# A change to a kernel

A Trainium2 kernel in raw Bass. Each change is traced through the code before it is run; then its result is given, and at the end why.

## The inputs

From the reference program:

~~~python
D_MODEL = 1024
BATCH = 1
SEQ = 256
DEPTH = 2
HEAD_DIM = 64
N_DIFF_HEADS = 4
DIFF_V_DIM = 2 * HEAD_DIM
DIFF_QK = N_DIFF_HEADS * 2 * HEAD_DIM
DIFF_WIDTH = N_DIFF_HEADS * DIFF_V_DIM
N_FOX_HEADS = 8
FOX_WIDTH = N_FOX_HEADS * HEAD_DIM
N_BUCKETS = 32
MAX_DISTANCE = 128
Q_BLOCK = 128
N_KEYS = 128
N_EXPERTS = N_KEYS * N_KEYS
PEER_HEADS = 8
PEER_TOPK = 16
PEER_QDIM = 256
PEER_HALF = PEER_QDIM // 2
TOKEN_BLOCK = 128
EPS = 1e-6
IN_SIZES = (DIFF_QK, DIFF_QK, DIFF_WIDTH, FOX_WIDTH, FOX_WIDTH, FOX_WIDTH, N_FOX_HEADS, D_MODEL, D_MODEL)
IN_WIDTH = sum(IN_SIZES)
N_META = 16
BLOCK = 128
MLA_HEADS = 4
Q_LORA = 256
KV_LORA = 256
QK_NOPE = 128
QK_ROPE = 64
QK_HEAD = QK_NOPE + QK_ROPE
V_HEAD = 128
MLA_WIDTH = MLA_HEADS * V_HEAD
RET_HEADS = 4
RET_HEAD = 128
RET_WIDTH = RET_HEADS * RET_HEAD
MIX_WIDTH = MLA_WIDTH + RET_WIDTH
IN_SIZES_2 = (Q_LORA, KV_LORA, QK_ROPE, RET_WIDTH, RET_WIDTH, RET_WIDTH, RET_WIDTH)
N_IN = sum(IN_SIZES_2)
ROPE_BASE = 10000.0
def setup_inputs(seed=0):
    out = dict(first_inputs(seed))
    for name, value in second_inputs(seed + 1).items():
        if name != "x":
            out[name + "_2"] = value
    return out
def setup_inputs(seed=0):
    import zlib
    import numpy as np
    out = dict(_drawn_inputs(seed))
    spreads = {}
    factors = {'norm2_g': 4.837,
     'q_a_norm_g_2': 6.656,
     'kv_a_norm_g_2': 2.85,
     'q_norm_g_2': 6.089,
     'k_norm_g_2': 6.881,
     'mla_out_norm_g_2': 3.222,
     'ret_norm_g_2': 5.749,
     'ret_norm_b_2': 5.63,
     'ffn_norm_g_2': 3.385}
    for name, (base, spread) in spreads.items():
        noise = np.random.default_rng([zlib.crc32(name.encode()), seed]).standard_normal(out[name].shape)
        drawn = base * np.exp(spread * noise) if base else spread * noise
        out[name] = __import__('jax').numpy.asarray(drawn.astype(out[name].dtype))
    for name, factor in factors.items():
        out[name] = (out[name] * factor).astype(out[name].dtype)
    return out
~~~

## The kernel

This version passes the check below. Parts that the changes do not touch are left out, as marked.

~~~python
import math
from contextlib import ExitStack
import numpy as np
import concourse.bass as bass
from concourse import mybir
ALU = mybir.AluOpType
ACT = mybir.ActivationFunctionType
AX = mybir.AxisListType
F32 = mybir.dt.float32
U32 = mybir.dt.uint32
P = 128
D = 1024
KC = D // P
SEQ = 256
META = 16
T2 = SEQ + META
DEPTH = 2
# ... lines 18 to 31 left out
MH = 4
RH = 4
# ... lines 34 to 48 left out
NC1 = 596
C2_N1, C2_N2, C2_QA, C2_KVA, C2_QG, C2_KG, C2_MO, C2_RG, C2_RB, C2_KPE = 0, 8, 16, 18, 20, 22, 24, 28, 32, 36
NC2 = C2_KPE + KC * 64
K_ID, K_FLIP, K_MASK, K_IOTA, K_OH = 0, 128, 256, 512, 562
# ... lines 53 to 58 stand in the diff
NG = len(GROUPS_A)
GA = {n: i for i, n in enumerate(GROUPS_A)}
FREED = {"bc1": ("a_h", KC + 1), "dbc": ("a_y", 1), "fo0": ("a_fo", 1), "fo1": ("a_fo", 2),
         "do0": ("a_do", 1), "do1": ("a_do", 2), "out0": ("a_x", 1), "out1": ("a_x", 2)}
# ... lines 63 to 91 left out
        for part, g in enumerate(turns):
# ... lines 93 to 121 left out
T0 = META + P
LATE = 4
def groups2(t, l):
    return (["st1", "cqA", "cqB", "bc1"] + (["fbc"] if l == 0 else []) + ["kpe", "qnA", "qnB", "sa", "qr", "knA", "knB", "v"]
            + (["vm"] if t == 0 else []) + ["rqA", "sqk", "rqB", "rkA", "rkB", "rv"]
            + (["rvm"] if t == 0 else []) + ["rgA", "rgB", "sm", "mbA", "mbB", "sr", "rbA", "rbB"]
            + [f"out{c}" for c in "ABCD"] + ["g0", "st2", "u0", "bc2"] + [f"{x}{j}" for j in range(1, FC // 2) for x in "gu"]
# ... lines 129 to 135 left out
FREED2 = {"fbc": ("b_f", KC), "kpe": ("b_kp", 1), "bc2": ("b_bc", 1), "rqA": ("b_rot", 1), "rqB": ("b_rot", 2),
          "rkA": ("b_rot", 3), "rkB": ("b_rot", 4),
          "rv": ("b_rv", 1), "rvm": ("b_rv", 2), "rgA": ("b_rg", 1), "rgB": ("b_rg", 2), "mbA": ("b_y", 2), "mbB": ("b_y", 4),
          "rbA": ("b_ty", 2), "rbB": ("b_ty", 4)}
FREED2.update({f"out{c}": ("b_x", i + 1) for i, c in enumerate("ABCD")})
FREED2.update({f"dn{c}": ("b_x", c + 5) for c in range(KC)})
FREED2.update({f"g{j}": ("b_g", j + 1) for j in range(1, FC // 2)})
FREED2.update({f"u{j}": ("b_act", j + 1) for j in range(1, FC // 2)})
FREED2.update({"g0": ("b_raw", 1), "u0": ("b_raw", 2)})
EVACS2 = {(t, l): [n for n in groups2(t, l) if n not in FREED2] for t, l in UNITS2}
S_USES = {0: ["meta", "m0", "m1", "m2", "m3", "r0", "r1", "r2", "r3"], 1: ["m0", "m1", "m2", "m3", "r0", "r1", "r2", "r3"]}
O_USES = ["m0", "m1", "r0", "m2", "r1", "m3", "r2", "r3"]
TURNS2 = {0: ["meta", "m0", "m1", "m2", "m3"], 1: ["m0", "m1", "m2", "m3"]}
def per_unit(name, t, l):
    first, meta = int(l == 0), int(t == 0)
# ... lines 151 to 160 stand in the diff
def group_order():
    units = [[(v, n) for n in groups2(t, l)] for v, (t, l) in enumerate(UNITS2)]
    early, units[2] = units[2][:len(EARLY)], units[2][len(EARLY):]
    for n, k in zip(early, EARLY):
# ... lines 165 to 171 left out
TILE_LAST2 = {t: (["cqB", "v" if t else "vm", "rqB", "rkB", "rv" if t else "rvm", "rgB", "outB", "outD"]
# ... lines 173 to 200 left out
def program(nc, x_in, meta_in, ws, c1_in, c2_in, fin_g, rel, k1_in, k2_in, euv, out):
    with ExitStack() as ctx:
        def sem(name):
            return ctx.enter_context(nc.semaphore(name))
# ... lines 205 to 207 left out
            def sb(name, shape, dt=F32):
                return stack.enter_context(nc.sbuf_tensor(name, shape, dt))
            return sb
        def part(buf, at, *shape):
            n = math.prod(shape)
            v = buf[:, at:at + n]
            names = "abc"[:len(shape)]
            if len(shape) == 1:
                return v
            return v.rearrange(f"p ({' '.join(names)}) -> p {' '.join(names)}",
                               **{k: s for k, s in zip(names, shape)})
# ... lines 219 to 222 left out
            def sb(n, shape, dt=F32):
                used[name] += math.prod(shape[1:])
                return base(n, shape, dt)
            return sb
        sb = tensors(ctx)
# ... lines 228 to 233 left out
        ident = kst[:, K_ID:K_ID + P]
# ... lines 235 to 237 left out
        zeros = eps[:, 2:3].to_broadcast([P, 512])
# ... lines 239 to 267 left out
        sb = region(ctx, "second")
        cols2 = sb("cols2", [P, NC2])
        k2st = sb("k2st", [P, NK2])
        kn0 = [sb(f"kn0_{l}", [P, MH, T0]) for l in range(DEPTH)]
        kr0 = [sb(f"kr0_{l}", [P, MH // 2, T0]) for l in range(DEPTH)]
        rk0 = [sb(f"rk0_{l}", [P, RH, T0]) for l in range(DEPTH)]
        v0, rv0 = ([sb(f"{n}0_{l}", [P, 512]) for l in range(DEPTH)] for n in ("v", "rv"))
        vm, rvm = ([sb(f"{n}m_{l}", [META, 512]) for l in range(DEPTH)] for n in ("v", "rv"))
        hB = sb("hB", [P, KC, T0])
# ... lines 277 to 279 left out
        with ExitStack() as ffn:
            sf = tensors(ffn)
            actT = sf("actT", [P, FC, T0])
            gt = sf("gt", [P, 2, 2, T0])
        cq = sb("cq", [P, 4, T0])
        sqo = cq
        kpg, kro, sqp = sb("kpg", [64, T0]), sb("kro", [64, T0]), sb("sqp", [64, T0])
        rq = sb("rq", [P, RH, T0])
        qn, qr = sb("qn", [P, MH, T0]), sb("qr", [P, MH // 2, T0])
        yT = sb("yT", [P, KC, T0])
        sqc, sqq, sqk, sqm = rq, yT[:, 0:4, :], yT[:, 4:8, :], qn
        soft = sb("soft", [P, 6 * T0 + 4 * P + 2 * T0 + 2 * P])
        bcs = sb("bcs", [P, T0])
        soft0, turned0 = soft[:, 0:6 * T0], soft[:, 6 * T0:]
        sqx = xr = part(soft, 0, KC, T0)
        gs = part(soft, KC * T0, 2, T0)
        nl0, ex0, pr0 = (part(soft0, 2 * T0 * i, 2, T0) for i in range(3))
# ... lines 297 to 302 stand in the diff
            sb("spare", [P, used["first"] - used["second"] + 64])
        cosR, sinR = (k2st[:, c:c + T2] for c in (K2_CR, K2_SR))
        cosM, sinM = (k2st[:, c:c + T2] for c in (K2_CM, K2_SM))
        mask2 = k2st[:, K2_MASK:K2_MASK + T2]
        with ExitStack() as gather_stage:
# ... lines 308 to 312 left out
            sil0, rot0 = part(h2n[:, 0, :], 0, RH, T0), part(h2n[:, 0, :], RH * T0, 2, T0)
            sq2_0 = part(h2n[:, 0, :], 0, KC, P)
# ... lines 315 to 324 left out
            toeplitz = part(row[:, 2, :], 0, DH, 256)
        with ExitStack() as late:
            sb = tensors(late)
            wlate = sb("wlate", [P, LATE, TILE])
            kn1, kr1 = sb("kn1", [P, MH, P]), sb("kr1", [P, MH // 2, P])
            rk1 = sb("rk1", [P, RH, P])
            v1, rv1 = sb("v1", [P, 512]), sb("rv1", [P, 512])
# ... lines 332 to 338 stand in the diff
        PA = [bank("pa0"), bank("pa1")]
        EA = [bank("ea0"), bank("ea1")]
        S = [bank("s0"), bank("s1")]
        PT = bank("ptb")
# ... lines 343 to 349 stand in the diff
        diag_done, e_step, e_gmax, e_idx, e_x = (sem(n) for n in (
            "diag_done", "e_step", "e_gmax", "e_idx", "e_x"))
        w_full = [sem(f"w_full{i}") for i in range(RING + len(EARLY1))]
        late_full = [sem(f"late_full{i}") for i in range(LATE)]
        row_full = [sem(f"row_full{i}") for i in range(ROWS + MORE)]
        x_full, const_full, meta_full, const2_full = (sem(n) for n in ("x_full", "const_full", "meta_full", "const2_full"))
        gain_full, kst_full, x1_full = (sem(n) for n in ("gain_full", "kst_full", "x1_full"))
        first_full, second_full = sem("first_full"), sem("second_full")
        memset_done, setup_dve = sem("memset_done"), sem("setup_dve")
        setup_pe, setup_act = sem("setup_pe"), sem("setup_act")
        head_done, head_query, head_scored, head_keys = (sem(n) for n in ("head_done", "head_query", "head_scored", "head_keys"))
        scratch_out, scratch_in, out_full = sem("scratch_out"), sem("scratch_in"), sem("out_full")
# ... lines 362 to 399 left out
            def wait(self, eng, name, k):
                eng.wait_ge(A[name], self.at(name, k))
            def inc(self, ins, name):
                ins.then_inc(A[name], 1)
            def filled(self, eng, group):
                self.wait(eng, "a_pj", GA[group] + 1)
# ... lines 406 to 410 left out
        class Unit:
            def __init__(self, v):
                self.v = v
                self.t, self.l = UNITS2[v]
                self.T = P if self.t else T0
                self.c = 1 if self.t else 2
                self.main = slice(0, P) if self.t else slice(META, T0)
                self.x = slice(T0, T2) if self.t else slice(0, T0)
                self.xmain = tokens_of(self.t)
                evacs = EVACS2[self.t, self.l]
                self.freed = {**FREED2, **{n: ("b_evac", i + 1) for i, n in enumerate(evacs)}}
                self.made = {}
            def at(self, name, k):
                return BASE[name][self.v] + k
            def wait(self, eng, name, k):
                eng.wait_ge(B[name], self.at(name, k))
            def inc(self, ins, name):
                ins.then_inc(B[name], 1)
                self.made[name] = self.made.get(name, 0) + 1
            def q(self, group):
                return PLACE2[self.v, group]
            def filled(self, eng, group):
                eng.wait_ge(A["a_pj"], UNITS * NG + self.q(group) + 1)
            def evacuated(self, eng, group):
                sem_, k = self.freed[group]
                self.wait(eng, sem_, k)
            def bank(self, group):
                return (PA + EA)[self.q(group) % RING2]
            def squared(self, eng, name):
                self.wait(eng, "b_sq", squares2(self.l).index(name) + 1)
            def rooted(self, eng, name):
                self.wait(eng, "b_r", roots2(self.l).index(name) + 1)
            def s_use(self, name):
                return S_USES[self.t].index(name)
            def check(self, names):
                for n in names:
                    if self.made.get(n, 0) != per_unit(n, self.t, self.l):
                        print("COUNT", self.v, n, self.made.get(n, 0), "declared", per_unit(n, self.t, self.l))
                        assert False, n
# ... lines 450 to 465 left out
        def _(sp):
# ... lines 467 to 470 left out
            for n in range(UNITS * TILES1):
# ... lines 472 to 481 left out
                if n == 8:
                    sp.dma_start(xT[:, :, 0:META], meta_in).then_inc(meta_full, 16)
# ... lines 484 to 498 left out
            for t in range(2):
                for k in range(0, KC, KC // 2):
                    sp.wait_ge(B["b_x"], Unit(2 * t + 1).at("b_x", 4 + k + KC // 2))
# ... lines 502 to 504 left out
        def _(pe):
            def attend(u):
# ... lines 507 to 609 left out
                if u == 0:
                    pe.wait_ge(const_full, 32)
                    pe.matmul(PT[0:DH, 0:384], relb[:], onehot, start=True, stop=True).then_inc(setup_pe, 1)
# ... lines 613 to 726 left out
            def experts():
# ... lines 728 to 754 left out
                pe.wait_ge(B["b_sr"], BASE["b_sr"][2])
# ... lines 756 to 759 left out
            def layer2(v):
# ... lines 761 to 763 left out
                pr, pt, rp = (pr1, pt1, rp1) if t else (pr0, pt0, rp0)
# ... lines 765 to 823 left out
                def s_bank(name):
                    i = U.s_use(name)
                    if v or i >= 2:
                        U.wait(pe, "b_sr", i - 1)
                    return S[(BASE["b_s"][v] + i) % 2]
                def o_part(name):
                    i = O_USES.index(name)
                    if v or i:
                        U.wait(pe, "b_or", i)
                    return O[:, 0:T]
                def pt_free(name):
                    i = TURNS2[t].index(name)
                    if v or i:
                        U.wait(pe, "b_pt", i)
                def meta_scores():
# ... lines 839 to 841 left out
                    for h in (0, 2, 1, 3):
                        o = b[0:META, h * META:(h + 1) * META]
                        if h == 1:
                            U.inc(m, "b_ms")
                            U.wait(pe, "b_ms", 1)
# ... lines 847 to 849 left out
                def meta_turn():
                    if t:
                        return
                    U.wait(pe, "b_mp", 1)
# ... lines 854 to 858 left out
                def scores(h):
                    b = s_bank(f"m{h}")
                    q, r = qn[:, h, main], qr[half(h), h // 2, main]
                    pe.matmul(b[:, 0:T0], q, kn0[l][:, h, 0:T0], start=True, stop=False)
                    m = pe.matmul(b[:, 0:T0], r, kr0[l][half(h), h // 2, 0:T0], start=False, stop=True)
                    if t:
                        pe.matmul(b[:, T0:T2], r, kr1[half(h), h // 2, 0:P], start=True, stop=False)
                        m = pe.matmul(b[:, T0:T2], q, kn1[:, h, 0:P], start=False, stop=True)
                    U.inc(m, "b_s")
                def turn(h):
                    U.wait(pe, "b_p", h + 1)
                    pt_free(f"m{h}")
                    for i, c in enumerate((0, META, T0)[:2 + t]):
                        m = pe.transpose(PT[:, i * P:(i + 1) * P], pr[:, h % 2, c:c + P], ident)
                    U.inc(m, "b_t")
                def values(h):
                    U.wait(pe, "b_pt", TURNS2[t].index(f"m{h}") + 1)
                    o = o_part(f"m{h}")
                    e = slice(h * P, (h + 1) * P)
                    pe.matmul(o[:, main], vm[l][:, e], pt[0:META, h % 2, 0:P], start=True, stop=False)
# ... lines 879 to 881 left out
                    else:
                        m = pe.matmul(o[:, 0:META], vm[l][:, e], msoft[:, 0, h * META:(h + 1) * META], start=True, stop=True)
                    U.inc(m, "b_o")
                def ret_scores(h):
# ... lines 886 to 896 stand in the diff
                    if h == 0:
                        U.wait(pe, "b_rv", per_unit("b_rv", t, l))
# ... lines 899 to 911 stand in the diff
                    for s in range(U.c):
                        for h in range(4):
                            for i, (x, sq_) in enumerate(parts):
                                if s == 0 and h == 0 and sq_:
                                    U.squared(pe, sq_)
                                w = min(P, 512 - at * n)
                                m = pe.matmul(b[:, at * n:at * n + w], rows(x, h, slice(0, x.shape[0]))[s],
# ... lines 919 to 975 left out
                pe.wait_ge(b_cols, 16 * (v + 1))
# ... lines 977 to 1000 left out
                if not t:
                    tokens("vm", wkv, 512, cq[:, 2:4, :], 2, slice(0, META), META)
# ... lines 1003 to 1021 left out
                yield
                if v == DEPTH:
                    pe.wait_ge(e_x, 2 * UNITS)
                if v:
# ... lines 1026 to 1031 stand in the diff
                w = weights(3, KC)
                features("rkA", w, (0, P), hB, KC)
                yield
                U.wait(pe, "b_kr", 2)
# ... lines 1036 to 1048 left out
                if not t:
                    tokens("rvm", w, 0, hB, KC, slice(0, META), META)
# ... lines 1051 to 1084 left out
                for i, b in enumerate(halves):
                    for k in range(MH):
                        if i == 0:
                            U.wait(pe, "b_y", k + 1)
# ... lines 1089 to 1092 left out
                for i, b in enumerate(halves):
                    for k in range(MH, KC):
                        if i == 0:
                            U.wait(pe, "b_y", k + 1)
# ... lines 1097 to 1101 left out
                if not t:
                    features("outA", w, (0, P), yT, KC, P, ("b_y", {k: k + 1 for k in range(KC)}))
# ... lines 1104 to 1114 left out
                features("u0", w, (2 * P, 3 * P), xr, KC)
                spread("bc2", "n2", [(167, 168)])
                yield
                yield
                for j in range(1, FC // 2):
# ... lines 1120 to 1132 stand in the diff
            for _ in window_order(0, attend, experts, layer2):
                pass
        @block.scalar
        def _(act):
            def attend(u):
# ... lines 1138 to 1141 left out
                tx, own = tokens_of(tt), slice(tt * P, (tt + 1) * P)
                def out(name, dst, scale=1.0):
# ... lines 1144 to 1147 left out
                    T.inc(act.activation(dst, src, ACT.Copy, scale=scale), "a_evac")
# ... lines 1149 to 1187 left out
                if u == 0:
                    act.wait_ge(setup_pe, 1)
                    act.activation(gvec, PT[0:DH, 0:384], ACT.Copy).then_inc(setup_act, 1)
# ... lines 1191 to 1246 left out
                if u == 0:
# ... lines 1248 to 1253 left out
                    act.activation(keys[:, 0, 0:2 * P], T.bank("s0")[:, 0:2 * P], ACT.Copy, scale=st[:, 5:6]).then_inc(head_keys, 1)
# ... lines 1255 to 1263 left out
                if u == 0:
                    T.filled(act, "s0")
                    T.inc(act.activation(keys[:, 0, 2 * P:], T.bank("s0")[:, 2 * P:], ACT.Copy, scale=st[:, 5:6]), "a_evac")
# ... lines 1267 to 1281 left out
                queries(3)
                key_scores(2)
                key_scores(3)
                if u == 1:
# ... lines 1286 to 1292 stand in the diff
                act.activation(gexp[:, k % 2], gexp[:, k % 2], ACT.Exp).then_inc(gate_exp, 1)
            def experts():
                for k in range(TURNS_E):
                    for g in range(GROUPS):
# ... lines 1297 to 1306 left out
            def layer2(v):
                U = Unit(v)
                t, l, T, c, main = U.t, U.l, U.T, U.c, U.main
                kn = kn1 if t else kn0[l]
                nl, ex, pt = (nl1, ex1, pt1) if t else (nl0, ex0, pt0)
                n = T2 if t else T0
# ... lines 1313 to 1319 left out
                def deviation(name, k, first=False):
                    U.filled(act, name)
                    b = U.bank(name)
                    if first:
                        U.inc(act.activation(stb[:, 16:17], b[:, k * P:k * P + 1], ACT.Identity, scale=EPS / D, bias=eps[:, 3:4]), "b_m")
                        U.wait(act, "b_m", 1)
# ... lines 1326 to 1329 left out
                    U.inc(act.activation(stb[:, 152 + r.start:152 + r.stop], first_columns(b, r.start, r.stop, P), ACT.Sqrt, scale=1.0 / D, bias=eps[:, 0:1]),
                          "b_evac")
                def exps(h):
                    U.wait(act, "b_l", h + 1)
                    if h >= 2:
                        U.wait(act, "b_p", h - 1)
                    U.inc(act.activation(ex[:, h % 2, 0:n], nl[:, h % 2, 0:n], ACT.Exp, scale=stb[:, 40 + h:41 + h],
                                         bias=stb[:, 122 + h % 2:123 + h % 2], accum_out=stb[:, 126 + h % 2:127 + h % 2]), "b_e")
                def turned(h):
                    U.wait(act, "b_t", TURNS2[t].index(f"m{h}") + 1)
                    if h >= 2:
                        U.wait(act, "b_o", O_USES.index(f"m{h - 2}") + 1)
                    k = (2 + t) * P
                    U.inc(act.activation(pt[:, h % 2, 0:k], PT[:, 0:k], ACT.Copy), "b_pt")
                def outputs(name):
                    i = O_USES.index(name)
                    U.wait(act, "b_o", i + 1)
                    at = int(name[1]) + (RH if name[0] == "r" else 0)
                    U.inc(act.activation(yT[:, at, 0:T], O[:, 0:T], ACT.Copy), "b_or")
                def silu_gate(p):
                    name = f"rg{'AB'[p]}"
                    U.wait(act, "b_rg", p + 1)
# ... lines 1352 to 1357 stand in the diff
                        Unit(v - 1).filled(act, f"u{FC // 2 - 1}")
                for i in range(4):
                    if l:
                        Unit(v - 1).wait(act, "b_x", 4 + 2 * i + 2)
                    square(sqx[:, 2 * i:2 * i + 2, 0:T], xT[:, 2 * i:2 * i + 2, U.x])
                if l == 0:
                    for i in range(KC):
                        m = act.activation((sq2_1 if t else sq2_0)[:, i, :], xT[:, i, U.xmain], ACT.Square, scale=fing[:, i:i + 1])
                        if i % 2:
                            U.inc(m, "b_sq")
# ... lines 1368 to 1371 left out
                for p in range(2):
# ... lines 1373 to 1376 left out
                    if p == 0:
                        act.wait_ge(b_cols, 16 * (v + 1))
                    act.activation(cq[:, 2 * p, 0:T], b[:, 0, :], ACT.Copy, scale=col((C2_QA, C2_KVA)[p]))
# ... lines 1380 to 1428 left out
                if not t:
                    U.wait(act, "b_ml", 1)
# ... lines 1431 to 1433 left out
                if not t:
                    U.wait(act, "b_t", 1)
# ... lines 1436 to 1456 left out
                U.wait(act, "b_or", O_USES.index("m3") + 1)
# ... lines 1458 to 1464 left out
                U.wait(act, "b_or", 8)
# ... lines 1466 to 1471 left out
                U.inc(m, "b_evac")
                yield
                yield
                for i in range(4):
                    U.wait(act, "b_x", i + 1)
# ... lines 1477 to 1482 left out
                U.inc(act.activation(bcs[:, 0:T], U.bank("bc2")[:, 0:T], ACT.Copy), "b_bc")
                yield
                U.wait(act, "b_raw", 1)
                U.inc(act.activation(gt[:, 0, :, 0:T], gs[:, :, 0:T], ACT.Tanh, scale=0.5), "b_gt")
                yield
                for j in range(1, FC // 2):
                    U.filled(act, f"g{j}")
                    if j >= 2:
                        U.wait(act, "b_act", j - 1)
                    U.inc(act.activation(gt[:, j % 2, :, 0:T], two(U.bank(f"g{j}")), ACT.Tanh, scale=0.5), "b_gt")
# ... lines 1493 to 1502 stand in the diff
            act.activation(st[:, 15:16], eps[:, 0:1], ACT.Sqrt)
            for _ in window_order(1, attend, experts, layer2):
                pass
        @block.vector
        def _(dve):
# ... lines 1508 to 1520 left out
            def attend(u):
# ... lines 1522 to 1524 left out
                tx, own = tokens_of(tt), slice(tt * P, (tt + 1) * P)
# ... lines 1526 to 1810 left out
            def layer2(v):
# ... lines 1812 to 1814 left out
                nl, ex, pr, rp = (nl1, ex1, pr1, rp1) if t else (nl0, ex0, pr0, rp0)
# ... lines 1816 to 1820 left out
                def bstep(ins):
                    ins.then_inc(b_step, 1)
                    settled["b"] += 1
                def bsettle():
                    dve.wait_ge(b_step, settled["b"])
# ... lines 1826 to 1843 left out
                def rotate(name, dst, p, k):
                    U.filled(dve, name)
                    b, tmp = two(U.bank(name)), (rot1 if t else rot0)[:, 0:2, 0:T]
                    U.wait(dve, "b_rr" if k > 1 else "b_qr", max(k - 1, 1))
# ... lines 1848 to 1864 left out
                def fold():
                    U.wait(dve, "b_sq", squares2(l).index("qr") + 1)
# ... lines 1867 to 1879 left out
                def s_read(name):
                    i = U.s_use(name)
                    U.wait(dve, "b_s", i + 1)
                    return S[(BASE["b_s"][v] + i) % 2]
                def logits(h):
                    b = s_read(f"m{h}")
                    if h >= 2:
                        U.wait(dve, "b_e", h - 1)
                    U.inc(dve.tensor_tensor_reduce(out=nl[:, h % 2, 0:n], in0=b[:, 0:n], in1=mask2[:, T2 - n:T2], scale=-1.0,
                                                   scalar=BIG, op0=ALU.add, op1=ALU.min,
                                                   accum_out=stb[:, 124 + h % 2:125 + h % 2]), "b_sr")
                    U.wait(dve, "b_sr", U.s_use(f"m{h}") + 1)
                    U.inc(tt_(stb[:, 122 + h % 2:123 + h % 2], stb[:, 124 + h % 2:125 + h % 2], stb[:, 32 + h:33 + h], ALU.mult), "b_l")
                def probs(h):
                    U.wait(dve, "b_e", h + 1)
                    p = h % 2
                    bstep(dve.reciprocal(stb[:, 128 + p:129 + p], stb[:, 126 + p:127 + p]))
                    if h >= 2:
                        U.wait(dve, "b_t", TURNS2[t].index(f"m{h - 2}") + 1)
                    bsettle()
                    U.inc(dve.tensor_scalar(pr[:, p, 0:n], ex[:, p, 0:n], stb[:, 128 + p:129 + p], None, ALU.mult), "b_p")
                def decayed(h):
                    b = s_read(f"r{h}")
                    if h >= 2:
# ... lines 1904 to 1911 stand in the diff
                    U.inc(m, "b_sr")
                heads = lambda x: x.rearrange("p (h k) -> p h k", h=MH)
                wide = lambda x: x.unsqueeze(2).to_broadcast([META, MH, META])
                def meta_logits():
                    if t:
                        return
                    b = heads(s_read("meta")[0:META, 0:MH * META])
                    x = heads(msoft[:, 0, :])
                    U.inc(tt_(x, b, mask2[0:META, T0:T0 + META].unsqueeze(1).to_broadcast([META, MH, META]), ALU.add), "b_sr")
                    U.wait(dve, "b_sr", 1)
                    bstep(tt_(x, x, wide(stb[0:META, 36:40]), ALU.mult))
# ... lines 1923 to 1925 left out
                    U.inc(tt_(x, x, wide(mcol[:, 0, :]), ALU.subtract), "b_ml")
                def meta_probs():
                    if t:
                        return
                    U.wait(dve, "b_me", 1)
# ... lines 1931 to 1936 left out
                def gate_scaled(p):
                    name = f"rg{'AB'[p]}"
                    U.filled(dve, name)
                    U.wait(dve, "b_rr", 4)
                    U.inc(tt_((rot1 if t else rot0)[:, :, 0:T], two(U.bank(name)), each(bcs[:, 0:T], 2), ALU.mult), "b_rg")
                def gated(p):
                    U.wait(dve, "b_rt", p + 1)
# ... lines 1944 to 1948 left out
                if l == 0:
                    dve.wait_ge(b_cols, 16 * (v + 1))
# ... lines 1951 to 1984 left out
                if v == 0:
                    dve.wait_ge(const2_full, 16)
# ... lines 1987 to 1996 left out
                U.inc(turn64(qr[:, :, 0:T], qr[:, :, 0:T], MH // 2, 2), "b_qr")
                yield
                rotate("rqA", rq, 0, 1)
# ... lines 2000 to 2011 left out
                U.wait(dve, "b_sk", 1)
                bstep(dve.reciprocal(stb[:, 74:74 + 4 * c], stb[:, 66:66 + 4 * c]))
                bsettle()
                for s in range(c):
# ... lines 2016 to 2021 stand in the diff
                    tt_(kr[0:64, p, 0:T], kro[:, 0:T], S[p][0:64, 0:T], ALU.mult)
                    U.inc(tt_(kr[64:128, p, 0:T], kro[:, 0:T], S[p][0:64, T:2 * T], ALU.mult), "b_kr")
                for p in range(2):
                    U.wait(dve, "b_ks", p + 3)
                    x = kn[:, 2 * p:2 * p + 2, 0:T]
                    U.inc(stt(x, x, col(C2_KG), two((PT, O)[p]), ALU.mult, ALU.mult), "b_kn")
# ... lines 2028 to 2036 left out
                centered("rv", rv1[:] if t else rv0[l][:], P, 1)
# ... lines 2038 to 2040 left out
                if not t:
                    centered("rvm", rvm[l][:], META, 2)
# ... lines 2043 to 2069 left out
                for h in range(RH):
# ... lines 2071 to 2074 left out
                    U.wait(dve, "b_ty", h + 1)
                    U.inc(stt(x, x, rgb[:, 4 + h:5 + h], sil[:, h, 0:T], ALU.add, ALU.mult), "b_y")
                yield
                for i in range(4):
# ... lines 2079 to 2082 left out
                    U.wait(dve, "b_x", i + 1)
# ... lines 2084 to 2097 left out
                U.wait(dve, "b_bc", 1)
# ... lines 2099 to 2102 left out
                for j in range(FC // 2):
                    g = gt[:, j % 2, :, 0:T]
                    U.wait(dve, "b_gt", j + 1)
                    if j == 0:
# ... lines 2107 to 2109 left out
                        U.wait(dve, "b_g", 1)
                        U.inc(tt_(gs[:, :, 0:T], two(U.bank("u0")), scaled, ALU.mult), "b_raw")
                        U.wait(dve, "b_raw", 2)
                        up = gs[:, :, 0:T]
                    else:
                        U.filled(dve, f"g{j}")
                        U.inc(stt(g, g, 1.0, two(U.bank(f"g{j}")), ALU.add, ALU.mult), "b_g")
                        U.wait(dve, "b_g", j + 1)
                        U.filled(dve, f"u{j}")
                        up = two(U.bank(f"u{j}"))
                    U.inc(tt_(actT[:, 2 * j:2 * j + 2, 0:T], g, up, ALU.mult), "b_act")
                    yield
                for i in range(KC):
                    U.filled(dve, f"dn{i}")
                    x = xT[:, i, U.x]
                    U.inc(stt(x, U.bank(f"dn{i}")[:, 0:T], 0.5, x, ALU.mult, ALU.add), "b_x")
                    if l == 0 and i:
                        if i == 1:
                            dve.wait_ge(b_cols, 16 * (v + 2))
                        U.wait(dve, "b_x", 4 + i)
                        gained(Unit(v + 1), i - 1)
                        if i == KC - 1:
                            U.wait(dve, "b_x", 4 + KC)
# ... lines 2133 to 2139 stand in the diff
            dve.memset(eps[:, 0:1], EPS)
            dve.memset(eps[:, 1:2], 1.0).then_inc(memset_done, 1)
            for _ in window_order(1, attend, experts, layer2):
                pass
# ... lines 2144 to 2162 left out
                    pool.wait_ge(A["a_pj"], GA[LAST_GROUP[tile]] + 1)
# ... lines 2164 to 2199 left out
        tiles.append(padded(np.concatenate([chunks(q, 768), chunks(kv, 1024)], axis=2)))
# ... lines 2201 to 2204 left out
    return np.concatenate(tiles, axis=0)
# ... lines 2206 to 2220 left out
def layout_cols2(a):
    out = np.zeros((DEPTH, P, NC2), np.float32)
    for l in range(DEPTH):
# ... lines 2224 to 2229 left out
        for at, name in ((C2_QG, "q_norm_g_2"), (C2_KG, "k_norm_g_2")):
            o[:, at] = a[name][l][:P]
            o[:, at + 1] = np.tile(a[name][l][P:], 2)
        o[:, C2_KPE:] = a["w_in_2"][l][:, 512:576].reshape(KC, P, 64).transpose(1, 0, 2).reshape(P, KC * 64)
    return out
def constants1():
    k = np.zeros((P, NK1), np.float32)
    p = np.arange(P)
    k[:, K_ID:K_ID + P] = np.eye(P)
    k[:, K_FLIP:K_FLIP + P] = np.eye(P)[::-1]
    causal = np.where(p[:, None] >= p[None, :], 0.0, NEG)
    k[:, K_MASK + P:K_MASK + 2 * P] = causal
    k[:, K_IOTA:K_IOTA + CAND] = np.arange(CAND)
    y = np.arange(384)
    dist = np.maximum(255 - y, 0)
    exact = BUCKETS // 2
    nf = np.maximum(dist, 1).astype(np.float32)
    large = exact + (np.log(nf / exact) / np.float32(math.log(MAX_DIST / exact)) * (BUCKETS - exact)).astype(np.int32)
    bucket = np.where(dist < exact, dist, np.minimum(large, BUCKETS - 1))
# ... lines 2249 to 2258 stand in the diff
    for dim, c, s in ((128, K2_CR, K2_SR), (64, K2_CM, K2_SM)):
        inv = (np.float32(10000.0) ** (-np.arange(0, dim, 2, dtype=np.float32) / dim)).astype(np.float32)
        ang = (pos[None, :] * inv[:, None]).astype(np.float32)
        k[:, c:c + T2] = np.tile(np.cos(ang), (2 * P // dim, 1))
        k[:, s:s + T2] = np.tile(np.concatenate([np.sin(ang), -np.sin(ang)]), (P // dim, 1))
    k[:, K2_MASK:K2_MASK + T2] = np.where((T0 + p)[:, None] >= np.arange(T2)[None, :], 0.0, NEG)
    return k
def kernel(**inputs):
    import concourse.bacc as bacc
    from concourse.bass_utils import run_bass_kernel_spmd
    a = {k: np.asarray(v) for k, v in inputs.items()}
    feed = {
        "x": a["x"][0].T.reshape(KC, P, 2, P).transpose(1, 2, 0, 3),
        "meta": a["meta_tokens_2"].T.reshape(KC, P, META).transpose(1, 0, 2),
# ... lines 2273 to 2279 left out
        "experts": np.concatenate([a["expert_u"], a["expert_v"]], axis=2),
# ... lines 2281 to 2292 left out
~~~

## The check

Each version is built for the chip and then run in the instruction-level simulator with its race detector on. The run must end, and the outputs must be finite and agree with the reference within bounds. A version can fail by a data race, a semaphore race, a deadlock, NaN or inf, wrong values, a read of memory that it has not written, or a refusal by the build. The simulator fills memory that was never written with NaN and refuses most reads of bytes that still belong to an earlier tile.

## Change 1, to the kernel above

~~~diff
--- before.py
+++ after.py
@@ -53,6 +53,7 @@
 NK1 = K_OH + 384
 K2_D, K2_CR, K2_SR, K2_CM, K2_SM, K2_MASK = 0, 1088, 1360, 1632, 1904, 2176
 NK2 = K2_MASK + T2
+K2_XI = NK2
 GROUPS_A = (["st1", "dq", "bc1", "dk", "dv", "fq", "fk", "ff", "fv"] + [f"gate{t}" for t in range(4)]
             + ["dst", "fo0", "dbc", "fo1", "do0", "do1", "out0", "out1", "st2", "wq0", "s0", "hn0", "hn1"]
             + ["wq1", "wq2", "s1", "wq3", "s2", "s3"])
@@ -151,10 +152,10 @@
     return {"b_evac": len(EVACS2[t, l]), "b_sq": len(squares2(l)), "b_r": len(roots2(l)), "b_sk": 1, "b_ks": 4, "b_gq": 1, "b_f": KC * first, "b_m": first, "b_bc": 1, "b_kp": 1, "b_xr": KC, "b_raw": 2,
             "b_h": 2 * KC, "b_rot": 4, "b_rr": 4, "b_kr": 2, "b_hs": 1, "b_fold": 1, "b_ms": meta, "b_kn": 2, "b_qr": 1, "b_rv": 1 + meta, "b_rt": 2, "b_rg": 2, "b_ty": RH,
             "b_y": 8, "b_x": 4 + KC, "b_gt": FC // 2, "b_g": FC // 2, "b_act": FC // 2, "b_s": len(S_USES[t]), "b_sr": len(S_USES[t]),
-            "b_l": MH, "b_e": MH, "b_p": MH, "b_ml": meta, "b_me": meta, "b_mp": meta, "b_t": len(TURNS2[t]),
+            "b_zt": meta, "b_kz": meta, "b_zs": meta, "b_zc": meta, "b_rx": 1 - meta, "b_l": MH, "b_e": MH, "b_p": MH, "b_ml": meta, "b_me": meta, "b_mp": meta, "b_t": len(TURNS2[t]),
             "b_pt": len(TURNS2[t]), "b_o": 8, "b_or": 8}[name]
 PER_UNIT = ["b_evac", "b_sq", "b_r", "b_sk", "b_ks", "b_gq", "b_f", "b_m", "b_bc", "b_kp", "b_xr", "b_raw", "b_h", "b_rot", "b_rr", "b_kr", "b_hs", "b_fold", "b_ms", "b_kn", "b_qr", "b_rv", "b_rt", "b_rg",
-            "b_ty", "b_y", "b_x", "b_gt", "b_g", "b_act", "b_s", "b_sr", "b_l", "b_e", "b_p", "b_ml", "b_me", "b_mp", "b_t", "b_pt",
+            "b_ty", "b_y", "b_x", "b_gt", "b_g", "b_act", "b_s", "b_sr", "b_zt", "b_kz", "b_zs", "b_zc", "b_rx", "b_l", "b_e", "b_p", "b_ml", "b_me", "b_mp", "b_t", "b_pt",
             "b_o", "b_or"]
 BASE = {n: [sum(per_unit(n, t, l) for t, l in UNITS2[:v]) for v in range(len(UNITS2) + 1)] for n in PER_UNIT}
 EARLY = (4,)
@@ -297,6 +298,7 @@
         rot = soft0[:, 0:4 * T0].rearrange("p (h t) -> p h t", h=4)
         pt0, rp0 = part(turned0, 0, 2, 2 * P), part(turned0, 4 * P, 2, T0 + P)
         sqr = part(turned0, 0, MH // 2, T0)
+        kz, kzm = part(soft, 2 * T0, RH, P), part(soft, 2 * T0 + RH * P, RH, P)
         msoft = sb("msoft", [META, 3, MH * META])
         mcol = sb("mcol", [META, 4, MH])
         if used["first"] > used["second"]:
@@ -332,7 +334,8 @@
             nl1, ex1, pr1 = (sb(n, [P, 2, T2]) for n in ("nl1", "ex1", "pr1"))
             late_rows = sb("late_rows", [P, KC * P])
             sil1, rot1, sq2_1 = part(late_rows, 0, RH, P), part(late_rows, RH * P, 2, P), part(late_rows, 0, KC, P)
-            pt1, rp1 = sb("pt1", [P, 2, 3 * P]), sb("rp1", [P, 2, 3 * P])
+            pt1, rp1 = sb("pt1", [P, 2, 3 * P]), sb("rp1", [P, 2, P])
+            xi, rqx = sb("xi", [P, RH, P]), sb("rqx", [P, RH, P])
         early = [row[:, i:i + 2, :].rearrange("p a n -> p (a n)") for i in range(ROWS - 2 * len(EARLY1), ROWS, 2)]
         ring = [wring[:, 0, :], wring[:, 1, :], w3] + early
         expert_rows = [row[:, i, :] for i in range(ROWS)] + [more[:, i, :] for i in range(MORE)]
@@ -343,7 +346,7 @@
         O = bank("ob")
         A = {n: sem(n) for n in PER_TILE}
         B = {n: sem(n) for n in PER_UNIT}
-        b_step, b_cols = sem("b_step"), sem("b_cols")
+        b_step, b_cols, xi_full = sem("b_step"), sem("b_cols"), sem("xi_full")
         a_step, a_lam, a_lexp, a_cols = sem("a_step"), sem("a_lam"), sem("a_lexp"), sem("a_cols")
         u_free, v_free = sem("u_free"), sem("v_free")
         gelu_done, gate_exp, e_acc = sem("gelu_done"), sem("gate_exp"), sem("e_acc")
@@ -886,11 +889,10 @@
                     if h == 0:
                         U.wait(pe, "b_rr", 4)
                     b = s_bank(f"r{h}")
-                    pe.matmul(b[0:META, 0:T], rk0[l][:, h, 0:META], rq[:, h, 0:T], start=True, stop=True)
                     if t:
-                        pe.matmul(b[:, P:2 * P], rk1[:, h, :], rq[:, h, 0:P], start=True, stop=True)
-                        m = pe.matmul(b[:, 2 * P:3 * P], rk0[l][:, h, META:T0], rq[:, h, 0:P], start=True, stop=True)
+                        m = pe.matmul(b[:, 0:P], rk1[:, h, :], rq[:, h, 0:P], start=True, stop=True)
                     else:
+                        pe.matmul(b[0:META, 0:T], rk0[l][:, h, 0:META], rq[:, h, 0:T], start=True, stop=True)
                         m = pe.matmul(b[:, T0:T0 + P], rk0[l][:, h, META:T0], rq[:, h, main], start=True, stop=True)
                     U.inc(m, "b_s")
                 def ret_sums(h):
@@ -899,13 +901,30 @@
                     U.wait(pe, "b_sr", U.s_use(f"r{h}") + 1)
                     o = o_part(f"r{h}")
                     e = slice(h * P, (h + 1) * P)
-                    pe.matmul(o, rvm[l][:, e], rp[0:META, h % 2, 0:T], start=True, stop=False)
                     if t:
-                        pe.matmul(o, rv1[:, e], rp[:, h % 2, P:2 * P], start=False, stop=False)
-                        m = pe.matmul(o, rv0[l][:, e], rp[:, h % 2, 2 * P:3 * P], start=False, stop=True)
+                        if h == 0:
+                            U.wait(pe, "b_rx", 1)
+                            Unit(l).wait(pe, "b_zc", 1)
+                        pe.matmul(o, rk0[l][:, h, 0:P], rqx[:, h, :], start=True, stop=False)
+                        m = pe.matmul(o, rv1[:, e], rp[:, h % 2, 0:P], start=False, stop=True)
                     else:
+                        pe.matmul(o, rvm[l][:, e], rp[0:META, h % 2, 0:T], start=True, stop=False)
                         m = pe.matmul(o[:, main], rv0[l][:, e], rp[:, h % 2, T0:T0 + P], start=False, stop=True)
                     U.inc(m, "b_o")
+                def keys_turned():
+                    U.wait(pe, "b_sr", len(S_USES[t]))
+                    for h in range(RH):
+                        pe.transpose(S[0][:, h * P:(h + 1) * P], rk0[l][:, h, META:T0], ident)
+                        m = pe.transpose(S[1][0:META, h * P:(h + 1) * P], rk0[l][:, h, 0:META], ident)
+                    U.inc(m, "b_zt")
+                def state_sums():
+                    U.wait(pe, "b_kz", 1)
+                    U.wait(pe, "b_pt", len(TURNS2[t]))
+                    for h in range(RH):
+                        e = slice(h * P, (h + 1) * P)
+                        pe.matmul(PT[:, e], kz[:, h, :], rv0[l][:, e], start=True, stop=False)
+                        m = pe.matmul(PT[:, e], kzm[0:META, h, :], rvm[l][:, e], start=False, stop=True)
+                    U.inc(m, "b_zs")
                 def head_sums(name, parts, n):
                     b = group(name)
                     at = 0
@@ -1026,6 +1045,8 @@
                     U.wait(pe, "b_sr", 0)
                     U.wait(pe, "b_pt", 0)
                     U.wait(pe, "b_or", 0)
+                    if BASE["b_zc"][v]:
+                        U.wait(pe, "b_zc", 0)
                 U.rooted(pe, "k")
                 for b, at in zip(S + [PT, O], (74, 76, 82, 84)):
                     key_spread(b, at)
@@ -1120,13 +1141,17 @@
                     w = weights(8 + j, KC)
                     features(f"g{j}", w, (0, P), hB, KC, P, ("b_h", {k: KC + k + 1 for k in range(KC)}) if j == 1 else None)
                     features(f"u{j}", w, (2 * P, 3 * P), hB, KC)
+                    if j == 1 and not t:
+                        keys_turned()
+                    if j == 3 and not t:
+                        state_sums()
                     yield
                 for c in range(KC):
                     w = weights(8 + FC // 2 + c, FC, FC * P)
                     first = ("b_act", {k: k // 2 + 1 for k in range(FC)}) if c == 0 else None
                     features(f"dn{c}", w, (0,), actT, FC, P, first)
                     yield
-                U.check(["b_s", "b_ms", "b_t", "b_o", "b_ks"])
+                U.check(["b_s", "b_ms", "b_t", "b_o", "b_ks", "b_zt", "b_zs"])
             pe.wait_ge(memset_done, 1)
             for _ in range(4):
                 pe.matmul(EA[1][:], ones[:].to_broadcast([P, P]), ones[:].to_broadcast([P, 512]), start=True, stop=True)
@@ -1286,7 +1311,7 @@
                     act.dma_start(cols[:, 0:NC1], c1_in[1, :, :]).then_inc(a_cols, 16)
                 if u == UNITS - 1:
                     act.dma_start(cols2[:, 0:NC2], c2_in[0, :, :]).then_inc(b_cols, 16)
-                    act.dma_start(k2st[:], k2_in).then_inc(const2_full, 16)
+                    act.dma_start(k2st[:], k2_in[:, 0:NK2]).then_inc(const2_full, 16)
                 yield
             def gate_exps(k):
                 act.wait_ge(e_gmax, k + 1)
@@ -1352,6 +1377,8 @@
                     U.inc(act.activation(sil[:, 2 * p:2 * p + 2, 0:T], (rot1 if t else rot0)[:, :, 0:T], ACT.Tanh, scale=0.5), "b_rt")
                 if l == 0:
                     act.wait_ge(e_x, 2 * (3 + t))
+                    if t:
+                        act.dma_start(xi[:, :, :].rearrange("p h n -> p (h n)"), k2_in[:, K2_XI:K2_XI + RH * P]).then_inc(xi_full, 16)
                     if v == 0:
                         act.wait_ge(meta_full, 32)
                     else:
@@ -1493,10 +1520,22 @@
                     if j == 1 and v < 2 * DEPTH - 1:
                         U.wait(act, "b_h", 2 * KC)
                         act.dma_start(cols2[:, 0:NC2], c2_in[UNITS2[v + 1][1], :, :]).then_inc(b_cols, 16)
+                    if j == 2 and not t:
+                        U.wait(act, "b_zt", 1)
+                        U.wait(act, "b_act", 1)
+                        U.filled(act, "u0")
+                        for h in range(RH):
+                            e, d = slice(h * P, (h + 1) * P), K2_D + T2 * h
+                            act.activation(kz[:, h, :], S[0][:, e], ACT.Copy, scale=k2st[:, d + P - 1:d + P])
+                            m = act.activation(kzm[0:META, h, :], S[1][0:META, e], ACT.Copy, scale=k2st[0:META, d + T0 - 1:d + T0])
+                        U.inc(m, "b_kz")
+                    if j == 4 and not t:
+                        U.wait(act, "b_zs", 1)
+                        U.inc(act.activation(rk0[l][:, :, 0:P], PT[:].rearrange("p (h n) -> p h n", h=RH), ACT.Copy), "b_zc")
                     yield
                 for i in range(KC):
                     yield
-                U.check(["b_evac", "b_m", "b_bc", "b_sq", "b_sk", "b_e", "b_pt", "b_or", "b_rt", "b_gt", "b_me"])
+                U.check(["b_kz", "b_zc", "b_evac", "b_m", "b_bc", "b_sq", "b_sk", "b_e", "b_pt", "b_or", "b_rt", "b_gt", "b_me"])
             act.dma_start(onehot, k1_in[0:BUCKETS, K_OH:NK1]).then_inc(const_full, 16)
             act.dma_start(relb[:], rel).then_inc(const_full, 16)
             act.wait_ge(memset_done, 1)
@@ -1904,8 +1943,7 @@
                         U.wait(dve, "b_o", O_USES.index(f"r{h - 2}") + 1)
                     d = k2st[:, K2_D + T2 * h:K2_D + T2 * (h + 1)]
                     if t:
-                        tt_(rp[0:META, h % 2, 0:P], b[0:META, 0:P], d[0:META, T0:T2], ALU.mult)
-                        m = tt_(rp[:, h % 2, P:3 * P], b[:, P:3 * P], d[:, 0:2 * P], ALU.mult)
+                        m = tt_(rp[:, h % 2, 0:P], b[:, 0:P], d[:, 0:P], ALU.mult)
                     else:
                         tt_(rp[0:META, h % 2, 0:T0], b[0:META, 0:T0], d[0:META, 0:T0], ALU.mult)
                         m = tt_(rp[:, h % 2, T0:T0 + P], b[:, T0:T0 + P], d[:, 0:P], ALU.mult)
@@ -2016,6 +2054,10 @@
                     m = dve.tensor_scalar(stb[:, 82 + 4 * s:86 + 4 * s], stb[:, 74 + 4 * s:78 + 4 * s], stb[:, 20 + s:21 + s], None, ALU.mult)
                 U.inc(m, "b_r")
                 rotate("rqB", rq, 1, 2)
+                if t:
+                    dve.wait_ge(xi_full, 16)
+                    U.wait(dve, "b_rr", 2)
+                    U.inc(tt_(rqx[:, :, :], rq[:, :, 0:T], xi[:, :, :], ALU.mult), "b_rx")
                 yield
                 for p in range(2):
                     U.wait(dve, "b_ks", p + 1)
@@ -2133,7 +2175,7 @@
                             gained(Unit(v + 1), i)
                     yield
                 U.check(["b_r", "b_gq", "b_f", "b_kp", "b_xr", "b_raw", "b_rot", "b_rr", "b_kr", "b_hs", "b_fold", "b_kn", "b_qr", "b_rv", "b_rg", "b_ty", "b_y", "b_x", "b_g",
-                         "b_act", "b_sr", "b_l", "b_p", "b_ml", "b_mp"])
+                         "b_act", "b_sr", "b_rx", "b_l", "b_p", "b_ml", "b_mp"])
             dve.memset(ones[:], 1.0)
             dve.memset(eps[:, 2:3], 0.0)
             dve.memset(eps[:, 3:4], EPS * EPS)
@@ -2249,10 +2291,11 @@
     k[:BUCKETS, K_OH:K_OH + 384] = bucket[None, :] == np.arange(BUCKETS)[:, None]
     return k
 def constants2():
-    k = np.zeros((P, NK2), np.float32)
+    k = np.zeros((P, NK2 + RH * P), np.float32)
     p = np.arange(P)
     for h in range(RH):
         lg = math.log(1.0 - 2.0 ** (-5.0 - h))
+        k[:, K2_XI + P * h:K2_XI + P * (h + 1)] = np.exp((p + 1) * lg)
         diff = np.arange(T2)[None, :] - p[:, None]
         k[:, K2_D + T2 * h:K2_D + T2 * (h + 1)] = np.where(diff >= 0, np.exp(np.maximum(diff, 0) * lg), 0.0) * P ** -0.5
     pos = np.arange(T2, dtype=np.float32)
~~~

### Trace

1. Hunks in order.
   - K2_XI is a column offset past NK2.
   - The counts b_zt, b_kz, b_zs, b_zc (one per t=0 unit) and b_rx (one per t=1 unit) are added.
   - kz and kzm are views of `soft`.
   - rp1 shrinks to [P,2,P], and xi and rqx [P,4,128] are new in `late`.
   - xi_full is a new semaphore.
   - For t=1, ret_scores keeps one matmul, and ret_sums reads rk0 and rqx.
   - keys_turned writes S[0] and S[1]; state_sums writes PT.
   - key_spread gains a b_zc wait. PE calls the new helpers at j=1 and j=3.
   - The k2st DMA is sliced, and the xi DMA is added.
   - ACT writes kz and kzm at j=2, and rk0[:, :, 0:128] at j=4.
   - DVE's `decayed` narrows for t=1, and DVE makes rqx.
   - constants2 widens by 512 columns.

2. Arithmetic. Tile 0 holds positions 0..143 and tile 1 starts at T0=144. The table is d[p,c] = exp((c-p)lg)·P^-0.5.
   - Main key p sits at 16+p. Its scale column d+127 gives 127-p, which is the distance to 143.
   - Meta key p uses column 143, which gives 143-p.
   - xi at query i is exp((i+1)lg), the distance from 143 to 144+i. The sum is the old distance, and P^-0.5 enters once.
   - rk0 is [dim, h, token]. Its transpose gives [token, dim], so `matmul(PT[:, e], kz, rv0)` yields [dim, e]. `matmul(o, rk0[...0:P], rqx)` then yields [e, query], the layout of the old result. The values agree.

3. PSUM accumulation. For h=0..3, `start=True` covers columns h·128..h·128+127 and the next matmul closes the group. The Trainium skill's PSUM page says the start clears bits over the whole bank on the written quadrants. Each group is already complete when the next start arrives, so no partial sum is lost. In ret_sums for t=1, the first matmul starts all of o and the second adds over the same extent. PT holds 512 fp32, exactly one bank.

4. Operand rules. S[1][0:META] takes a transpose of a [128,16] slice, so the output is [16,128]. kzm[0:META] and rvm both have 16 partitions from 0. The ACT scales are [P,1] and [16,1] columns of k2st starting at partition 0. ACT writes fp32 to SBUF. No operand is illegal.

5. Does kz overwrite live bytes? kz takes soft columns 544..1055 and kzm 1056..1567. xr covers soft 0..2175 and is the operand of `features("u0", ..., xr, KC)`. ACT does `U.filled(act, "u0")` before writing, so PE has finished u0 and the earlier g0. gs starts at 2176, outside. The softmax buffers are finished by the FFN.

6. The ffn overlay also needs a sum. actT plus gt take FC·272+1088 columns. The buffers before soft take cq 1088, three at 272, rq 1088, qn 1088, qr 544 and yT 2176, which is 6800. With FC=22 the overlay reaches 7072, soft column 272, below 544. With FC=24 it would reach 816 and gt would meet kz. FC is on a line left out; the chosen offset 2·T0 fits 22, but this is not settled by the page.

7. Who overwrites kz before state_sums reads it? The next writer of soft is `square(sqx...)` in the next unit, after `Unit(v - 1).filled(act, "u{FC // 2 - 1}")` or the b_x waits. PE issues those groups after state_sums, and the skill's TensorE page says matmuls complete in program order. The kz reads are over.

8. S banks inside one unit. keys_turned waits `U.wait(pe, "b_sr", len(S_USES[t]))`, so all 9 S uses are read. ACT waits b_zt before reading. PE waits b_kz in state_sums at j=3, so the next unit's writes to S come after the ACT reads. PT: state_sums waits b_pt 5, all turns copied. ACT reads PT after b_zs. The next unit's key_spread writes PT after `U.wait(pe, "b_zc", 0)`. For v=1 the base is 1 and for v=2 it is 2, so both wait. For v=0 the guard skips, with nothing earlier.

9. rk0 overwrite. ACT writes rk0[:, :, 0:128] after b_zs. The transposes that read it were earlier on PE, and the b_s scores earlier still. In tile 1, `Unit(l).wait(pe, "b_zc", 1)` addresses v=l, so v=2 waits for 1 and v=3 for 2. The removed t=1 reads of rk0 as keys are gone from ret_scores, so no reader of the old contents remains.

10. Deadlock check.
    - PE j=1 finishes u1, then waits b_sr, already produced in attention.
    - ACT at j=2 needs b_zt and b_act 1; DVE j=0 needs g0, u0 and b_gt 1, all earlier.
    - PE at j=3 waits b_kz from ACT's j=2 part, which depends only on g2 and earlier work.
    - ACT at j=4 needs b_zs from PE's j=3 part. DVE at j=3 needs gt 4, issued before ACT's j=4.
    
    No cycle appears.

11. Declared counts. b_zt, b_kz, b_zs and b_zc are each incremented once when t=0, and b_rx once when t=1. S uses are unchanged at 8 and 9. The checks agree.

12. rqx. DVE waits `b_rr` 2, after both query rotations, and xi_full 16. The DMA is issued only for l=0, t=1, so once. In v=3 rqx is rewritten long after unit 2's ret_sums, whose outputs DVE already consumed through b_y. xi lies in `late`, over the gather stage. The DMA follows `act.wait_ge(e_x, 2 * (3 + t))`, which is 8: all expert units have delivered. Unit 1's readers of the h2n views finished before its b_x.

13. Space. `late` loses 512 columns from rp1 and gains 1024: net 2 KiB per partition. The total cannot be formed. Six semaphores are added; the printed names do not give a total with certainty.

14. Can experts collide with the new use of S? PE's experts code has `pe.wait_ge(B["b_sr"], BASE["b_sr"][2])`, so the last expert unit uses banks freed by unit 1's attention, apparently S. That wait does not cover keys_turned of v=1. If those writes fell between j=1 and j=3 of unit 1, or their readers were unfinished at j=1, S would race. If they come after j=3, PE has already waited b_kz and S is free. PT would need b_zc, but the printed wait on b_sr alone points to S. window_order is left out. The `e_x` wait stands at unit 2's key_spread and at ACT's unit 2 start, which suits an expert ending late in unit 1. Open, leaning to closed.

15. Weighing. Algebra, counts, waits and bank reuse within layer2 close on printed lines. The riskiest new access is kz over xr and beside gt. `U.filled(act, "u0")` closes the xr side, while FC leaves the gt side open. The expert use of S during unit 1 is the other open place and would show as a data race. No certain fault is found, so a pass is the forecast.

Verdict before the run: it passes the check (chance of passing: 66 in 100).

### Result

The version passed the check. It also gave the right result on a Trainium2 chip.

## Why change 1 passed

A near version failed with a data race:

~~~text
RaceCondition: Single-core race (core 0)
WRITE(soft) without proper synchronization with prior op READ(gt) which is DVE instruction #2935, but this WRITE is only synchronized with DVE instructions through #2931.
Prior Instruction I-16799 : DVE TensorTensor wait:S[a_pj]>=167 out=[dt.float32@actT_set+288:[[3168, 128], [1, 288]]] in=[dt.float32@gt_set+288:[[576, 128], [1, 288]], dt.float32@ea0_set:[[512, 128], [1, 288]]] op=AluOpType.mult  update:S[b_act]++1
[cut]
~~~

From that version to this one:

~~~diff
--- before.py
+++ after.py
@@ -299,5 +299,5 @@
         pt0, rp0 = part(turned0, 0, 2, 2 * P), part(turned0, 4 * P, 2, T0 + P)
         sqr = part(turned0, 0, MH // 2, T0)
-        kz, kzm = part(soft, 0, RH, P), part(soft, RH * P, RH, P)
+        kz, kzm = part(soft, 2 * T0, RH, P), part(soft, 2 * T0 + RH * P, RH, P)
         msoft = sb("msoft", [META, 3, MH * META])
         mcol = sb("mcol", [META, 4, MH])
~~~

The risk is `kz` and `kzm` reusing columns of `soft` during the FFN. `T0 = META + P` is 144. The buffers printed before `soft` in that scope take 3600 columns. The message's `actT` row of 3168 gives FC = 22, and its `gt` row is 576, so the overlay is 3744 columns and reaches `soft` column 144. This assumes the two stacks start together, which the message supports.

The near version put `kz` at column 0, over the last 144 columns of `gt`, in slot 1. The named DVE multiply reads `gt_set+288` and writes `actT_set+288`, so it is j = 1. ACT's copy waited only for `U.wait(act, "b_act", 1)`, which covers j = 0. `part(soft, 2 * T0, RH, P)` starts at 288, beyond `gt`.

The shifted views still overlap `xr` (0..1151), and `kzm` (800..1311) overlaps `gs` (1152..1439). `U.filled(act, "u0")` ends PE's reads of `xr`, and `b_act` 1 follows DVE's last read of `gs`. The deciding rule, that a write must be ordered after earlier reads of the same bytes, comes from the message; the offsets come from the code.

The trace in hindsight. The deciding work is steps 5 and 6, both computed with 272 for `T0`, which is 144.
- Step 5, "kz takes soft columns 544..1055 and kzm 1056..1567": 288..799 and 800..1311. "xr covers soft 0..2175": 0..1151. "gs starts at 2176, outside": it starts at 1152, inside `kzm`; the unnamed closing wait is `b_act` 1.
- Step 6, "FC·272+1088": FC·144 + 576. "which is 6800": 3600. With 22 the overlay ends at column 144, not "soft column 272"; with 24, at 432, not "816".

Step 6 left FC open; the message settles it at 22. Step 14 rested on the left-out `window_order`; the simulator reported no race there.

To carry over. When scratch is placed in a buffer that an earlier scope's tiles overlay, sum both layouts in columns with the real tile width, and match each overlapped slot to a wait covering its last reader, including the later turn of a double-buffered tile.
